# A change to a kernel

A Trainium2 kernel in raw Bass. Each change is traced through the code before it is run; then its result is given, and at the end why.

## The inputs

From the reference program:

~~~python
D_MODEL = 1024
BATCH = 1
SEQ = 256
DEPTH = 2
CHUNK = 64
Q_BLOCK = 128
MEM_LEN = 256
GMLP_BLOCK = 128
A_GROUPS = 4
A_CH = 128
A_WIDTH = A_GROUPS * A_CH
B_HEADS = 4
B_HEAD_DIM = 128
B_WIDTH = B_HEADS * B_HEAD_DIM
C_HEADS = 4
C_QK_DIM = 64
C_V_DIM = 2 * C_QK_DIM
C_WIDTH = C_HEADS * C_V_DIM
D_GROUPS = 8
D_WIDTH = 512
CONV_W = 3
EVEN_IN = 2 * A_WIDTH + 3 * B_WIDTH + B_HEADS
ODD_IN = 2 * (2 * C_HEADS * C_QK_DIM) + C_WIDTH + 3 * D_WIDTH
EVEN_MIX = A_WIDTH + B_WIDTH
ODD_MIX = C_WIDTH + D_WIDTH
M_HEADS = 4
M_HEAD_DIM = D_MODEL // M_HEADS
D_FF = 2816
N_EXPERTS = 8
TOP_K = 2
D_FF_EXPERT = 3584
REL_BUCKETS = 32
REL_MAX_DIST = 128
EPS = 1e-6
N_EVEN = (DEPTH + 1) // 2
N_ODD = DEPTH // 2
HEAD_DIM = 128
RET_HEADS = D_MODEL // (2 * HEAD_DIM)
RET_DK = HEAD_DIM
RET_DV = HEAD_DIM
HGRN_HEADS = D_MODEL // (2 * HEAD_DIM)
HGRN_DK = HEAD_DIM
HGRN_DV = HEAD_DIM
RET_WIDTH = RET_HEADS * RET_DV
HGRN_WIDTH = HGRN_HEADS * HGRN_DV
RET_QK_W = RET_HEADS * RET_DK
def setup_inputs(seed=0):
    out = dict(first_inputs(seed))
    for name, value in second_inputs(seed + 1).items():
        if name != "x":
            out[name + "_2"] = value
    return out
def setup_inputs(seed=0):
    import zlib
    import numpy as np
    out = dict(_drawn_inputs(seed))
    spreads = {}
    factors = {'norm_mem_q': 3.057,
     'norm_mem_kv': 3.335,
     'diff_lambda_q1': 5.048,
     'ret_norm_w_2': 8.0,
     'hgrn_norm_w_2': 8.0,
     'hgrn_lb_logits_2': 8.0,
     'norm1_w_2': 5.809,
     'norm2_w_2': 6.62,
     'ada_b_2': 3.301,
     'conv_b_2': 34.26,
     'final_norm_w_2': 7.366}
    for name, (base, spread) in spreads.items():
        noise = np.random.default_rng([zlib.crc32(name.encode()), seed]).standard_normal(out[name].shape)
        drawn = base * np.exp(spread * noise) if base else spread * noise
        out[name] = __import__('jax').numpy.asarray(drawn.astype(out[name].dtype))
    for name, factor in factors.items():
        out[name] = (out[name] * factor).astype(out[name].dtype)
    return out
~~~

## The kernel

This version passes the check below. Parts that the changes do not touch are left out, as marked.

~~~python
from contextlib import ExitStack
import math
import numpy as np
import concourse.bass as bass
from concourse import mybir
ACT = mybir.ActivationFunctionType
ALU = mybir.AluOpType
F32 = mybir.dt.float32
F32R = mybir.dt.float32r
I32 = mybir.dt.int32
AX = mybir.AxisListType
P = 128
D = 1024
KB = D // P
S = 256
NT = S // P
# ... lines 17 to 21 left out
NE = 8
# ... lines 23 to 87 left out
    before = len(units)
# ... lines 89 to 146 left out
class Groups:
# ... lines 148 to 158 left out
    def bank(self, key, i=0):
        return self.at[key, i][0]
# ... lines 161 to 170 left out
    def filled(self, ins, key, i=0):
        ins.then_inc(self.full[self.at[key, i][0]], 1)
    def drained(self, ins, key, i=0):
        ins.then_inc(self.free[self.at[key, i][0]], 1)
def build(nc, w, out):
    ctx = ExitStack()
    with ctx:
# ... lines 178 to 195 left out
        Z, Z_r = sb_both("Z", [P, 11 * 1024])
# ... lines 197 to 201 left out
        tiny = sb("tiny", [P, 256])
        cnt_i = sb("cnt_i", [P, 1], I32)
        line = sb("line", [H, SPAN])
        bank = [ctx.enter_context(nc.psum_tensor(f"bank{i}", [P, 512], F32)) for i in range(8)]
# ... lines 206 to 216 left out
        def zs(i, n=1):
            return Z[:, i * 1024:(i + n) * 1024]
# ... lines 219 to 221 left out
        def tny(n):
            a = tiny[:, tcur[0]:tcur[0] + n]
# ... lines 224 to 233 left out
        rcol = tny(4).rearrange("p (i t) -> p i t", i=2)
        hcol = tny(8)
        lg, selr, comb, pos = (tny(16).rearrange("p (t e) -> p t e", t=2) for _ in range(4))
# ... lines 237 to 247 left out
        G = Groups(psum_full, psum_free)
# ... lines 249 to 266 left out
        PER = dict(sq=8, sqa=1, rc=1, hrc=1, xn=8, xh=8, xl=0, mh=8, ml=8, fa=1, fb=1, fc=1, wf=1, wfh=1, vsq=1, vss=1, vrm=1, vn=1, ya=4, ws0=1,
# ... lines 268 to 270 left out
                   wu=0, whi=0, wlo=0, mp=1, mq=1, lb1=1, lb2=1, r1=1, r2=1, rt=1, kq=1, dc=0, ac=0)
        sems = {k: sem("s_" + k) for k in PER}
        ABSENT = {"sq": (7,), "sqa": (7, 8), "rc": (7,), "xn": (7,)}
        def W(eng, name, inst, k=1):
            inst -= sum(i < inst for i in ABSENT.get(name, ()))
            eng.wait_ge(sems[name], PER[name] * inst + k)
# ... lines 277 to 359 left out
        for k, n in (("rl", 1), ("nrm6", 1), ("hm", 4), ("rp", 1)):
# ... lines 361 to 534 left out
        def _(pe):
# ... lines 536 to 578 left out
            def proj_f(nm, j, key, x_hi=xh, x_lo=xl, have=(ready, ready), order=range(KB), between=None, paired=False):
                if paired:
# ... lines 581 to 584 left out
                    for m in range(2):
                        G.filled(done[m], key, 4 * j + m)
                for m in range(2 if paired else 0, 4):
# ... lines 588 to 593 left out
                    G.filled(block_products(bank[G.bank(key, i)][:, 0:S], hi, lo, x_hi, x_lo, have_hi, have_lo, order),
                             key, i)
            def proj_in_two(nm, key, have, order, between):
                have_hi, have_lo = have
                for half in range(2):
                    for m in range(4):
# ... lines 600 to 614 left out
                        if half:
                            G.filled(mm, key, m)
            def proj_t(nm, j, x_hi=xh, x_lo=xl, between=None):
                for q in range(4):
# ... lines 619 to 621 left out
                    for k in range(2):
                        kb = 2 * q + k
                        c = slice(k * 512, (k + 1) * 512)
                        for t in range(NT):
# ... lines 626 to 630 left out
                            if kb == KB - 1:
                                G.filled(mm, nm, 2 * j + t)
# ... lines 633 to 636 left out
            def norm_sums(i):
# ... lines 638 to 642 left out
                for n, kb in enumerate([0] + list(range(first, KB))):
                    if n:
                        W(pe, "sq", i, kb + 1)
                    for t in range(NT):
                        mm = pe.matmul(bank[G.bank(key)][:, t:t + 1], sqb(i, kb)[:, t * P:(t + 1) * P], ones[:, 0:1],
                                       start=(n == 0 and t == 0), stop=(kb == KB - 1), skip_group_check=True)
                G.filled(mm, key)
            def norm_spread(i):
# ... lines 651 to 654 left out
                W(pe, "rc", i)
                for t in range(NT):
                    mm = pe.matmul(bank[G.bank(key)][:, t * P:(t + 1) * P], rcol[:, i % 2, t:t + 1].to_broadcast([P, P]),
                                   ident, start=True, stop=True)
                G.filled(mm, key)
# ... lines 660 to 665 left out
            def head_norm_sums(i, sq):
                key = f"hn{i}"
                G.wait_free(pe, key)
                for h in range(H):
                    W(pe, "hsq", i, h + 1)
                    for t in range(NT):
# ... lines 672 to 674 left out
                G.filled(mm, key)
            def head_norm_spread(i):
                W(pe, "hrc", i)
                for g in range(2):
                    key = f"hb{i}"
                    G.wait_free(pe, key, g)
                    for n in range(4):
                        mm = pe.matmul(bank[G.bank(key, g)][:, n * P:(n + 1) * P],
                                       hcol[:, 4 * g + n:4 * g + n + 1].to_broadcast([P, P]), ident, start=True, stop=True)
                    G.filled(mm, key, g)
            def transposes(i, h):
# ... lines 686 to 692 left out
                G.filled(mm, key, h)
            def pv(i, h, v):
# ... lines 695 to 700 left out
                G.filled(mm, key, h)
            def ffn(i, ni, inst):
                norm(ni)
                have_hi, have_lo = split_ready(inst)
                for j in range(FB // 2):
                    key = f"ffn{i}.gu{j}"
                    for f in range(2):
                        if j == 0 and f == 0:
# ... lines 709 to 713 left out
                            G.filled(done[1], key, 0)
# ... lines 715 to 721 left out
                        G.filled(mm, key, f)
# ... lines 723 to 741 left out
                for d in range(KB):
                    for q in range(2):
                        mm = out_products(d, FB - 2 + q, *last[q])
                    if d % 2:
                        G.filled(mm, key, d // 2)
# ... lines 747 to 754 left out
            G.filled(mm, "f.f")
# ... lines 756 to 760 left out
            G.filled(pe.matmul(bank[G.bank("line")][0:H, 0:SPAN], cols[0:32, COLS["rel"][0]:COLS["rel"][0] + 4],
# ... lines 762 to 765 left out
            for h in range(H):
# ... lines 767 to 775 left out
                G.filled(mm, "f.S", h)
# ... lines 777 to 784 left out
            for g in range(H):
                G.wait_free(pe, "f.gm", g)
                for b in range(NT):
# ... lines 788 to 790 left out
                G.filled(mm, "f.gm", g)
# ... lines 792 to 801 left out
            def mem_attention(l, ni, smi, pvi):
# ... lines 803 to 810 left out
                for h in range(H):
                    key = f"m{l}.S"
                    G.wait_free(pe, key, h)
                    for c in range(2):
                        G.wait_drained(pe, f"m{l}.q", 2 * h + c)
                        G.wait_drained(pe, f"m{l}.k", 2 * h + c)
                    for t in range(2):
                        for c in range(2):
                            mm = pe.matmul(bank[G.bank(key, h)][:, t * S:(t + 1) * S],
                                           qm[:, 2 * h + c, t * P:(t + 1) * P], km[:, 2 * h + c, :],
                                           start=(c == 0), stop=(c == 1))
                    G.filled(mm, key, h)
                for j in range(2):
                    proj_t(f"m{l}.v", j, mh, ml)
                for h in range(H):
                    transposes(pvi, h)
                for h in range(H):
                    if h % 2 == 0:
                        G.wait_drained(pe, f"m{l}.v", h)
                        G.wait_drained(pe, f"m{l}.v", h + 1)
                    key, pT = f"m{l}.pv", PV[pvi][1]
                    G.wait_free(pe, key, h)
                    G.wait_drained(pe, f"m{l}.pT", h)
                    for c in range(2):
                        for kt in range(2):
                            mm = pe.matmul(bank[G.bank(key, h)][:, c * S:(c + 1) * S],
                                           vm[:, kt * D + (2 * h + c) * P:kt * D + (2 * h + c + 1) * P],
                                           pT[:, h, kt, :], start=(kt == 0), stop=(kt == 1))
                    G.filled(mm, key, h)
                have = (lambda kb: W(pe, "xh", SPLIT[f"m{l}.out"], kb + 1),
                        lambda kb: G.wait_drained(pe, f"m{l}.pv", kb // 2))
                for j in range(2):
                    proj_f(f"m{l}.out", j, f"m{l}.res", have=have if j == 0 else (ready, ready))
            mem_attention(0, 2, 1, 1)
            ffn(0, 3, "ffn0")
            norm(4)
            proj_f("o.q", 0, "o.q", have=split_ready("o"), paired=True)
            proj_f("o.k", 0, "o.k")
            pe.wait_ge(tile_in, 16)
            for h in range(H):
                G.wait_free(pe, "o.bm", h)
                G.filled(pe.matmul(bank[G.bank("o.bm", h)][:, 0:S], cst("flip"), tileR[:, h, :],
                                   start=True, stop=True), "o.bm", h)
            def diff_scores(half, key):
                q, k = fm(zs(0)), fm(zs(1))
                for h in range(H):
                    b, r = 2 * half + h // 2, 64 * (h % 2)
                    G.wait_free(pe, key, h)
                    G.wait_drained(pe, "o.q", b)
                    G.wait_drained(pe, "o.k", b)
                    for t in range(2):
                        mm = pe.matmul(bank[G.bank(key, h)][:, t * S:(t + 1) * S],
                                       q[r:r + 64, b, t * P:(t + 1) * P], k[r:r + 64, b, :], start=True, stop=True)
                    G.filled(mm, key, h)
            diff_scores(0, "o.SA")
            proj_t("o.v", 0)
            diff_scores(1, "o.SB")
            proj_f("o.h", 0, "o.h")
            proj_f("o.gb", 0, "o.gb")
            proj_f("o.gc", 0, "o.gc")
            for h in range(H):
                transposes(2, h)
            G.wait_drained(pe, "o.v", 0)
            G.wait_drained(pe, "o.v", 1)
            for h in range(H):
                pv(2, h, lambda kt: zs(2)[:, kt * 512 + h * P:kt * 512 + (h + 1) * P])
            proj_in_two("o.out", "o.res", split_ready("o.out"), (4, 5, 6, 7, 0, 1, 2, 3),
                        lambda m: head_norm_sums(0, zs(6)) if m == 1 else head_norm_spread(0) if m == 3 else None)
            proj_f("o.out", 1, "o.res")
            mem_attention(1, 5, 4, 3)
            def router_rows(kb):
                W(pe, "xn", 6, kb + 1)
                for t in range(2):
                    mm = pe.matmul(bank[G.bank("rl")][:, t * NE:(t + 1) * NE], xg[:, kb, t * P:(t + 1) * P],
                                   col("w_router", kb * NE, NE), start=(kb == 0 and t == 0), stop=(kb == KB - 1),
                                   skip_group_check=True)
                return mm
            def router_transposes(i):
                g, t = divmod(i, 2)
                G.wait_free(pe, "hm", i)
                for k in range(4):
                    mm = pe.transpose(bank[G.bank("hm", i)][:, k * P:(k + 1) * P],
# ... lines 893 to 902 stand in the diff
            keep_busy("nrm6", 1)
            W(pe, "r1", 0)
            G.wait_free(pe, "rp")
            rp = bank[G.bank("rp")]
            pe.matmul(rp[:, 0:NE], cst("before"), selr[:, 0, :], start=True, stop=True)
            pe.matmul(rp[:, NE:2 * NE], cst("before"), selr[:, 1, :], start=True, stop=False)
            pe.matmul(rp[:, NE:2 * NE], ones, selr[:, 0, :], start=False, stop=True)
            pe.matmul(rp[:, 2 * NE:3 * NE], ones, selr[:, 0, :], start=True, stop=False)
            G.filled(pe.matmul(rp[:, 2 * NE:3 * NE], ones, selr[:, 1, :], start=False, stop=True), "rp")
            router_transposes(3)
            keep_busy("nrm6", 1)
            G.wait_drained(pe, "rp")
            def gather(it, m, have=None):
                pe.wait_ge(m["sel"], it * 2 + 2)
                for kb in range(KB):
                    if have:
                        have(kb)
                    for t in range(2):
                        mm = pe.matmul(bank[4 + kb // 4][:, (kb % 4) * CAP:(kb % 4 + 1) * CAP],
                                       hm[:, t, kb * P:(kb + 1) * P], sel_t[:, t, :], start=(t == 0), stop=(t == 1))
                    if kb % 4 == 3:
                        mm.then_inc(m["gat"], 1)
            def hidden_transposes(it, j, m):
                pe.wait_ge(m["h"], it * NGU + j + 1)
                if j >= 2:
                    pe.wait_ge(m["hlo"], it * NGU + j - 1)
                for k in range(2):
                    mm = pe.transpose(bank[4 + j % 2][:, k * CAP:(k + 1) * CAP], sg[0:CAP, j % 2, k * P:(k + 1) * P],
                                      ident[0:CAP, 0:CAP])
                mm.then_inc(m["ht"], 1)
            def scatter(it, m, groups):
                pe.wait_ge(m["tev"], it + 1)
                pe.wait_ge(m["yev"], it * 2 + 2)
                pe.wait_ge(m["ylo"], it * 2 + 2)
                for g in groups:
                    pe.wait_ge(m["scd"], it * 4 + 1 + max(g - 1, 0))
                    for k in range(2):
                        d = 2 * g + k
                        dst = bank[6 + g % 2][:, k * S:(k + 1) * S]
                        pe.matmul(dst, y_hi[:, d * P:(d + 1) * P], selT, start=True, stop=False)
                        mm = pe.matmul(dst, y_lo[:, d * P:(d + 1) * P], selT, start=False, stop=True)
                    mm.then_inc(m["sc"], 1)
            def moe(it, m, ahead, defer):
                pe.wait_ge(m["glo"], it * 2 + 2)
                for j in range(NGU):
                    for q in range(4):
                        pe.wait_ge(m["lo"], (it * NU + j) * 4 + q + 1)
                        lo, hi = quarter(j, q, ring_r), w_hi[q]
                        for k in range(2):
                            kb = 2 * q + k
                            a = slice(kb * CAP, (kb + 1) * CAP)
                            c = slice(k * 512, (k + 1) * 512)
                            mm = products(bank[j % 2][0:CAP, :], GT_hi[:, a], GT_lo[:, a], hi[:, c], lo[:, c],
                                          kb == 0, kb == KB - 1)
                        mm.then_inc(m["used"], 1)
                    if j:
                        hidden_transposes(it, j - 1, m)
                    if defer and j in (1, 2):
                        scatter(it, m, range(2 * j - 2, 2 * j))
                    if j == 4:
                        pe.wait_ge(m["scd"], it * 4 + (4 if defer else 1))
                        pe.wait_ge(m["selc"], it + 1)
                        for t in range(2):
                            pe.transpose(bank[6][0:CAP, t * P:(t + 1) * P], sel_t[:, t, :], ident)
                        for t in range(2):
                            mm = pe.matmul(bank[6][0:CAP, S:S + 1], sel_t[:, t, :], share[:, t:t + 1], start=(t == 0), stop=(t == 1))
                        mm.then_inc(m["tr"], 1)
                for j in range(7):
                    pe.wait_ge(m["hlo"], it * NGU + 2 * j + 2)
                    for q in range(4):
                        fb = 4 * j + q
                        a = slice(fb * CAP, (fb + 1) * CAP)
                        pe.wait_ge(m["lo"], (it * NU + NGU + j) * 4 + q + 1)
                        lo, hi = quarter(NGU + j, q, ring_r), w_hi[q]
                        for h in range(2):
                            c = slice(h * 512, (h + 1) * 512)
                            mm = products(bank[2 + h][0:CAP, :], HE_hi[:, a], HE_lo[:, a], hi[:, c], lo[:, c],
                                          fb == 0, fb == FBE - 1)
                        mm.then_inc(m["used"], 1)
                    if j == 0:
# ... lines 983 to 1007 left out
            for kb in range(KB):
                W(pe, "sq", 8, kb + 1)
                for t in range(NT):
                    mm = pe.matmul(bank[G.bank("nrm8")][:, 2 * t:2 * t + 2], sqb(8, kb)[:, t * P:(t + 1) * P], both[:, kb, :],
                                   start=(kb == 0 and t == 0), stop=(kb == KB - 1), skip_group_check=True)
            G.filled(mm, "nrm8")
            G.wait_free(pe, "spread8")
            W(pe, "rc", 8)
            for t in range(NT):
                pe.matmul(bank[G.bank("spread8")][:, t * P:(t + 1) * P], root78[:, t:t + 1].to_broadcast([P, P]),
                          ident, start=True, stop=True)
            for t in range(NT):
                mm = pe.matmul(bank[G.bank("spread8")][:, S + t * P:S + (t + 1) * P],
                               quad[:, 2 + t:3 + t].to_broadcast([P, P]), ident, start=True, stop=True)
            G.filled(mm, "spread8")
            pe.wait_ge(swap_in, 16)
            for l in range(2):
# ... lines 1025 to 1031 left out
                for i in range(4):
# ... lines 1033 to 1036 left out
                    G.filled(pe.matmul(bank[G.bank(f"b{l}.rot", i)][:, :], swp(LATE, "rot"),
# ... lines 1038 to 1041 left out
                for h in range(H):
# ... lines 1043 to 1045 left out
                    G.filled(pe.matmul(bank[G.bank(key, h)][:, S:S + P], rk[:, h, P:S], rq[:, h, P:S],
                                       start=True, stop=True), key, h)
                def level(lv):
# ... lines 1049 to 1057 left out
                    for t in range(2):
# ... lines 1059 to 1062 left out
                        G.filled(mm, key, t)
                def level_x():
# ... lines 1065 to 1070 left out
                    G.filled(mm, f"b{l}.lvx")
                def linear_pv(key, v, sc):
                    for h in range(H):
# ... lines 1074 to 1080 left out
                        if h % 2:
                            G.filled(mm, key, h // 2)
# ... lines 1083 to 1114 left out
        def _(act):
# ... lines 1116 to 1133 left out
            def root(i):
                key = f"nrm{i}"
                G.wait_full(act, key)
                G.drained(act.activation(rcol[:, i % 2, :], bank[G.bank(key)][:, 0:NT], ACT.Sqrt, scale=1.0 / D, bias=eps),
# ... lines 1138 to 1160 left out
            def evac(key, i, dst, func=ACT.Copy, scale=1.0, width=S, off=0):
                G.wait_full(act, key, i)
                G.drained(act.activation(dst, bank[G.bank(key, i)][:, off:off + width], func, scale=scale), key, i)
# ... lines 1164 to 1181 left out
            def head_root(i):
                key = f"hn{i}"
                G.wait_full(act, key)
                G.drained(act.activation(hcol, bank[G.bank(key)][:, 0:8], ACT.Sqrt, scale=1.0 / P, bias=eps), key)
# ... lines 1186 to 1357 left out
            W(act, "rc", 6)
            high(0, 0, M1, w_full, before_moe, False, range(0, 2))
            for i in range(4):
                evac("hm", i, hm[:, i % 2, (i // 2) * 512:(i // 2 + 1) * 512], scale=rcol[:, 0, i % 2:i % 2 + 1], width=512)
            W(act, "r2", 0, 1)
            act.activation(comb.rearrange("p t e -> p (t e)"), comb.rearrange("p t e -> p (t e)"), ACT.Exp)\
# ... lines 1364 to 1477 left out
        def _(dve):
# ... lines 1479 to 1482 left out
            def modulation():
# ... lines 1484 to 1490 left out
                ins = dve.scalar_tensor_tensor(out=prod, in0=prod, scalar=1.0, in1=c_act[:, :], op0=ALU.mult, op1=ALU.mult,
# ... lines 1492 to 1506 left out
            def add_squares(i, kbs):
                for kb in kbs:
                    W(dve, "sq", i, kb + 1)
                    ins = dve.tensor_tensor(sqb(i, 0), sqb(i, 0), sqb(i, kb), ALU.add)
# ... lines 1511 to 1514 left out
            def norm_column(i):
                G.wait_drained(dve, f"nrm{i}")
                dve.reciprocal(rcol[:, i % 2, :], rcol[:, i % 2, :]).then_inc(sems["rc"], 1)
            def norm_apply(i, src=xT, dst=xn, hold=False):
# ... lines 1519 to 1526 left out
                if not hold:
                    G.drained(dve.memset(tiny[:, 255:256], 0.0), key)
            def norm(i, src=xT, dst=xn):
                norm_column(i)
                norm_apply(i, src, dst)
            def x_low(inst, base=None):
                for kb in range(KB):
                    W(dve, "xh", SPLIT[inst], kb + 1)
                    hi = XH[:, kb, :].bitcast(F32)
                    if base is None:
                        ins = dve.tensor_tensor(xn_r[:, kb, :], xn[:, kb, :], hi, ALU.subtract)
                    else:
                        ins = dve.scalar_tensor_tensor(out=xn_r[:, kb, :], in0=xn[:, kb, :],
# ... lines 1540 to 1553 left out
            def evac(key, i, dst, width=S):
                G.wait_full(dve, key, i)
                G.drained(dve.tensor_copy(dst, bank[G.bank(key, i)][:, 0:width]), key, i)
            def residual(key, gate=None, blocks=range(8)):
                for m in blocks:
                    G.wait_full(dve, key, m)
                    b = bank[G.bank(key, m)][:, 0:S]
                    if gate is None:
                        ins = dve.tensor_tensor(xT[:, m, :], b, xT[:, m, :], ALU.add)
                    else:
                        ins = dve.scalar_tensor_tensor(out=xT[:, m, :], in0=b, scalar=modc[:, gate + m:gate + m + 1],
                                                       in1=xT[:, m, :], op0=ALU.mult, op1=ALU.add)
                    G.drained(ins, key, m)
            def row_max(i, bias, after=None):
                key, Pb = SM[i]
                for h in range(H):
                    G.wait_full(dve, key, h)
                    src = bank[G.bank(key, h)][:, :].rearrange("p (t k) -> p t k", t=2)
                    if bias is not None:
                        G.drained(dve.tensor_tensor(Pb[:, h, :, :], src, bias(h), ALU.add), key, h)
# ... lines 1574 to 1579 left out
            def normalise(i, pvi, biased, final=True, heads=range(H)):
                key, Pb = SM[i]
                for h in heads:
                    W(dve, "sexp", i, h + 1)
                    dlink(dve.reciprocal(rinv[:, 2 * h:2 * h + 2], rsum[:, 2 * h:2 * h + 2]))
                    for t in range(2):
                        ins = dve.tensor_scalar(Pb[:, h, t, :], Pb[:, h, t, :], rinv[:, 2 * h + t:2 * h + t + 1],
                                                None, ALU.mult)
                        if not biased and t == 0:
                            G.drained(ins, key, h)
# ... lines 1590 to 1609 left out
            G.drained(dve.tensor_scalar(f1, f3, -1.0, None, ALU.mult), "f.f")
            G.wait_drained(dve, "f.f")
            dve.tensor_tensor_scan(f2, cst("ones")[0:H, 0:1].to_broadcast([H, S]), f1, 0.0, ALU.mult, ALU.add)\
# ... lines 1613 to 1617 left out
            G.drained(dve.tensor_copy(line[:, :], bank[G.bank("line")][0:H, 0:SPAN]), "line")
# ... lines 1619 to 1625 left out
            norm_column(1)
# ... lines 1627 to 1640 left out
            for g in range(H):
# ... lines 1642 to 1645 left out
                for b in range(NT):
                    ins = dve.scalar_tensor_tensor(out=yg[:, b * P:(b + 1) * P],
                                                   in0=bank[G.bank("f.gm", g)][:, b * P:(b + 1) * P],
                                                   scalar=col("v_gain", g), in1=bs, op0=ALU.mult, op1=ALU.add)
                G.drained(ins, "f.gm", g)
# ... lines 1651 to 1653 left out
            for h in range(H):
                W(dve, "xh", SPLIT["f.out"], 5 + h)
                G.drained(dve.tensor_tensor(xn_r[:, 4 + h, :], bank[G.bank("f.pv", h)][:, 0:S],
# ... lines 1657 to 1688 left out
            def mem_attention(l, ni, smi, pvi):
# ... lines 1690 to 1707 left out
                for h in range(H):
                    W(dve, "xh", SPLIT[f"m{l}.out"], 2 * h + 2)
                    G.drained(dve.tensor_tensor(xn_r[:, 2 * h:2 * h + 2, :].rearrange("p a b -> p (a b)"),
# ... lines 1711 to 1725 left out
            def ffn(i, ni, inst, base=None, gate=None):
# ... lines 1727 to 1731 left out
                def hidden(fb):
# ... lines 1733 to 1737 left out
                    G.drained(dve.tensor_tensor(h_raw[:, fb, :], bank[G.bank(key, f)][:, S:2 * S], sg[:, f, :],
# ... lines 1739 to 1771 left out
                for g in range(4):
# ... lines 1773 to 1775 left out
                    if gate is None:
                        ins = dve.tensor_tensor(xT[:, 2 * g:2 * g + 2, :], b[:, :].rearrange("p (a s) -> p a s", a=2),
                                                xT[:, 2 * g:2 * g + 2, :], ALU.add)
                    else:
                        for k in range(2):
                            m = 2 * g + k
                            ins = dve.scalar_tensor_tensor(out=xT[:, m, :], in0=b[:, k * S:(k + 1) * S],
                                                           scalar=modc[:, gate + m:gate + m + 1], in1=xT[:, m, :],
                                                           op0=ALU.mult, op1=ALU.add)
                    G.drained(ins, key, g)
# ... lines 1786 to 1798 left out
            for h in range(H):
                G.wait_full(dve, "o.bm", h)
                b = bank[G.bank("o.bm", h)]
                dve.tensor_tensor(BM[:, h, 0, 0:P], b[:, P:S], cst("chunk_mask")[:, P:2 * P], ALU.add)
                G.drained(dve.tensor_tensor(BM[:, h, 1, :], b[:, 0:S], cst("chunk_mask"), ALU.add), "o.bm", h)
            for h in range(H):
                G.wait_drained(dve, "o.bm", h)
            dlink(dve.memset(tiny[:, 255:256], 0.0))
            bias = lambda h: BM[:, h, :, :]
            row_max(2, bias)
            for h in range(H):
                normalise(2, 2, True, final=False, heads=[h])
                low(rows=False)
            for t in range(2):
                evac("o.v", t, zs(2)[:, t * 512:(t + 1) * 512], 512)
            row_max(3, bias, after=lambda h: low(h // 2, rows=False))
            for h in range(H):
                normalise(3, 2, True, final=False, heads=[h])
                W(dve, "p", 1, h + 1)
                dve.scalar_tensor_tensor(out=SM[3][1][:, h, :, :], in0=SM[3][1][:, h, :, :], scalar=lam[:, 5:6],
                                         in1=SM[2][1][:, h, :, :], op0=ALU.mult, op1=ALU.add)\
                    .then_inc(sems["pc"], 1)
                low(h // 2)
            low(4)
            y4, o4 = fm(zs(5)), fm(zs(3))
            for m in range(4):
                G.wait_full(dve, "o.gc", m)
                G.wait_drained(dve, "o.h", m)
                G.wait_drained(dve, "o.gb", m)
                G.drained(dve.tensor_tensor(y4[:, m, :], bank[G.bank("o.gc", m)][:, 0:S], o4[:, m, :], ALU.mult),
                          "o.gc", m)
                G.wait_drained(dve, "o.gc", m)
                dlink(dve.tensor_scalar(o4[:, m, :], y4[:, m, :], col("conv_w", 8 + m), None, ALU.mult))
                for k, name in ((1, 4), (2, 0)):
                    dlink(dve.scalar_tensor_tensor(out=o4[:, m, k:S], in0=y4[:, m, 0:S - k],
                                                   scalar=col("conv_w", name + m), in1=o4[:, m, k:S],
                                                   op0=ALU.mult, op1=ALU.add))
                dve.tensor_tensor(o4[:, m, :], o4[:, m, :], fm(zs(4))[:, m, :], ALU.mult).then_inc(sems["yd"], 1)
                low(rows=False)
            rows_low("o.out", zs(3), 4)
            def head_scaled(i, pvkey, Y, gain, gate=None, pair=2):
                for h in range(H):
                    a = slice(h * S, (h + 1) * S)
                    W(dve, "hsq", i, h + 1)
                    b = bank[G.bank(pvkey, h // pair)][:, (h % pair) * S:(h % pair + 1) * S]
                    if gate is None:
                        ins = dve.tensor_scalar(Y[:, a], b, gain(h), None, ALU.mult)
                    else:
                        ins = dve.scalar_tensor_tensor(out=Y[:, a], in0=b, scalar=gain(h), in1=gate[:, a],
                                                       op0=ALU.mult, op1=ALU.mult)
                    if h % pair == pair - 1:
                        G.drained(ins, pvkey, h // pair)
            def head_column(i):
                G.wait_drained(dve, f"hn{i}")
                dve.reciprocal(hcol, hcol).then_inc(sems["hrc"], 1)
            def head_normed(i, Y):
                for h in range(H):
                    a = slice(h * S, (h + 1) * S)
                    key, g = f"hb{i}", h // 2
                    G.wait_full(dve, key, g)
                    b = bank[G.bank(key, g)][:, (h % 2) * S:(h % 2 + 1) * S]
                    dve.tensor_tensor(Y[:, a], Y[:, a], b, ALU.mult).then_inc(sems["y"], 1)
                    if h % 2:
                        W(dve, "y", i, h + 1)
                        G.drained(dve.memset(tiny[:, 255:256], 0.0), key, g)
            head_scaled(0, "o.pv", zs(10), lambda h: subl[:, h:h + 1], pair=1)
            head_column(0)
            for h in range(H):
                G.wait_drained(dve, "o.pv", h)
            head_normed(0, zs(10))
            rows_low("o.out", zs(10), 0, 4)
            for m in range(4):
                low()
                residual("o.res", blocks=[m])
            mem_low(1)
            g7 = col("norm_final", 0, 8)
            dlink(dve.tensor_scalar(gA, modc[:, 8:16], 1.0, None, ALU.add))
            dlink(dve.tensor_tensor(gA, gA, col("norm1", 0, 8), ALU.mult))
            dlink(dve.tensor_tensor(gain78, gA, g7, ALU.mult))
            dve.memset(both[:, :, 0], 1.0)
            dlink(dve.tensor_tensor(both[:, :, 1], g7, g7, ALU.mult))
            for m in range(4, 8):
# ... lines 1881 to 1893 stand in the diff
            dlink(dve.tensor_tensor(eq, other, me, ALU.is_equal))
            dlink(dve.tensor_tensor(eq, eq, first, ALU.mult))
# ... lines 1896 to 1906 stand in the diff
                dlink(dve.tensor_tensor(comb2, comb2, sel2, ALU.mult))
                dlink(dve.tensor_reduce(den, comb, AX.X, ALU.add))
                dlink(dve.reciprocal(den, den))
                for t in range(2):
                    dlink(dve.tensor_scalar(comb[:, t, :], comb[:, t, :], den[:, t:t + 1], None, ALU.mult))
            G.wait_full(dve, "rp")
            rp = bank[G.bank("rp")]
            dlink(dve.tensor_copy(pos.rearrange("p t e -> p (t e)"), rp[:, 0:2 * NE]))
            dlink(dve.tensor_reduce(cntf[:, 0:1], rp[:, 2 * NE:3 * NE], AX.X, ALU.max))
            G.drained(dve.tensor_copy(cnt_i[:, :], cntf[:, 0:1]), "rp")
            def select(it, e, r, m):
                slots = cst("iota")[:, 0:CAP] if r is None else cst("iota")[:, bass.ds(r * CAP, CAP)]
                for t in range(2):
                    dve.tensor_scalar(sel_t[:, t, :], slots, pos[:, t, bass.ds(e, 1)], selr[:, t, bass.ds(e, 1)],
                                      ALU.is_equal, ALU.mult).then_inc(m["sel"], 1)
            def low_tokens(it, m, halves=range(2)):
                for b in halves:
                    a = slice(4 * b * CAP, 4 * (b + 1) * CAP)
                    dve.wait_ge(m["gev"], it * 2 + b + 1)
                    dve.tensor_tensor(GT_lo[:, a], bank[4 + b][:, 0:4 * CAP], GT_hi[:, a].bitcast(F32), ALU.subtract)\
                        .then_inc(m["glo"], 1)
            def expert_low(it, u, m, quarters=range(4)):
                for q in quarters:
                    dve.wait_ge(m["hi"], (it * NU + u) * 4 + q + 1)
                    dve.tensor_tensor(quarter(u, q, ring_r), quarter(u, q),
                                      w_hi[q].bitcast(F32), ALU.subtract).then_inc(m["lo"], 1)
            def add_scattered(it, m, groups):
                for g in groups:
                    dve.wait_ge(m["sc"], it * 4 + g + 1)
                    dve.tensor_tensor(xT[:, 2 * g:2 * g + 2, :],
                                      bank[6 + g % 2][:, :].rearrange("p (a s) -> p a s", a=2),
                                      xT[:, 2 * g:2 * g + 2, :], ALU.add).then_inc(m["scd"], 1)
            def moe(it, e, m, ahead, defer):
                dve.tensor_copy(share.unsqueeze(2), comb[:, :, bass.ds(e, 1)]).then_inc(m["selc"], 1)
                for u in range(NU):
                    if u < NU - 1:
                        expert_low(it, u + 1, m)
                    elif ahead:
                        expert_low(it + 1, 0, m)
                    if u < NGU:
                        dve.wait_ge(m["silu"], it * NGU + u + 1)
                        dve.tensor_tensor(sg[0:CAP, u % 2, :], bank[u % 2][0:CAP, S:2 * S], sg[0:CAP, u % 2, :],
                                          ALU.mult).then_inc(m["h"], 1)
                    if 0 < u <= NGU:
                        a = slice(2 * (u - 1) * CAP, 2 * u * CAP)
                        dve.wait_ge(m["hev"], it * NGU + u)
                        dve.tensor_tensor(HE_lo[:, a], bank[4 + (u - 1) % 2][:, 0:2 * CAP],
                                          HE_hi[:, a].bitcast(F32), ALU.subtract).then_inc(m["hlo"], 1)
                    if defer and u in (1, 2):
                        add_scattered(it, m, range(2 * u - 2, 2 * u))
                    if u == NGU + 1:
                        dve.wait_ge(m["tr"], it + 1)
                        if ahead:
                            select(it + 1, e + 1, None, m)
                    if u == NGU + 3 and ahead:
                        low_tokens(it + 1, m)
                for b in range(2):
                    a = slice(b * 512, (b + 1) * 512)
                    dve.wait_ge(m["yev"], it * 2 + b + (3 if defer else 1))
                    dve.scalar_tensor_tensor(out=y_lo[:, a], in0=bank[2 + b][0:CAP, :], scalar=slot_share,
                                             in1=y_hi[:, a].bitcast(F32), op0=ALU.mult, op1=ALU.subtract)\
                        .then_inc(m["ylo"], 1)
                if not defer:
                    add_scattered(it, m, range(4))
            dve.memset(tiny[:, 255:256], 0.0).then_inc(M1["scd"], 1)
            select(0, 0, None, M1)
            expert_low(0, 0, M1, range(0, 2))
            low_tokens(0, M1, range(0, 1))
            expert_low(0, 0, M1, range(2, 3))
            low_tokens(0, M1, range(1, 2))
            expert_low(0, 0, M1, range(3, 4))
            shares()
            G.wait_drained(dve, "rp")
            most = dve.value_load(cnt_i[0:1, 0:1])
            dve.tensor_scalar(selT, const[0:CAP, 0:S], 0.0, None, ALU.mult).then_inc(M1["tev"], 1)
            dve.tensor_scalar(y_hi, const[0:CAP, 0:D], 0.0, None, ALU.mult).then_inc(M1["yev"], 2)
            dve.tensor_scalar(y_lo, const[0:CAP, 0:D], 0.0, None, ALU.mult).then_inc(M1["ylo"], 2)
            with dve.Fori(0, NE - 1) as e:
                moe(e, e, M1, True, True)
            moe(NE - 1, NE - 1, M1, False, True)
            add_scattered(NE, M1, range(4))
            with dve.If(most > CAP):
                dve.wait_ge(M1["scd"], 4 * (NE + 1) + 1)
                dve.memset(tiny[:, 255:256], 0.0).then_inc(M2["scd"], 1)
# ... lines 1991 to 2002 left out
            G.drained(dve.tensor_tensor(m8, sums[:, :, 1], r7, ALU.mult), "nrm8")
# ... lines 2004 to 2007 left out
            dve.tensor_tensor(root78, m8, r7, ALU.mult).then_inc(sems["rc"], 1)
            def final_rows(kbs):
                for kb in kbs:
                    ins = dve.scalar_tensor_tensor(out=xT[:, kb, :], in0=xT[:, kb, :], scalar=col("norm_final", kb),
                                                   in1=bank[G.bank("spread8")][:, S:2 * S], op0=ALU.mult, op1=ALU.mult)
                    if kb == KB - 1:
                        G.drained(ins, "spread8")
            dve.wait_ge(swap_in, 16)
            dve.wait_ge(lmask_in, 16)
            for l in range(2):
# ... lines 2018 to 2041 left out
                dve.memset(tiny[:, 255:256], 0.0).then_inc(sems["z1"], 1)
# ... lines 2043 to 2047 left out
                dve.memset(tiny[:, 255:256], 0.0).then_inc(sems["kq"], 1)
# ... lines 2049 to 2059 left out
                for h in range(H):
                    G.wait_full(dve, f"b{l}.rk", h)
                    G.drained(dve.tensor_scalar(fm(zs(1))[:, h, :], bank[G.bank(f"b{l}.rk", h)][:, 0:S],
# ... lines 2063 to 2067 left out
                def level_exponents(lv):
                    if lv == 8:
                        b4, e4 = fm(z), fm(E)
                        end = lambda c: b4[:, :, 64 * c + 63:64 * c + 64].to_broadcast([P, H, 64])
# ... lines 2072 to 2080 left out
                    ref = b0[:, :, m - 1:m].to_broadcast([P, 4 * S // (2 * m), m])
# ... lines 2082 to 2095 left out
                def level_scores(lv):
                    if lv == 0:
                        for t in range(2):
                            key = f"b{l}.lv0"
                            G.wait_full(dve, key, t)
                            G.drained(dve.tensor_tensor(sc[:, :, 256 * t:256 * t + P], bank[G.bank(key, t)][:, :].rearrange(
                                "p (h i) -> p h i", h=H), lmask[:, 0:P].unsqueeze(1).to_broadcast([P, H, P]), ALU.mult), key, t)
                        return
                    if lv == 8:
                        G.wait_full(dve, f"b{l}.lvx")
                        G.drained(dve.tensor_copy(sc[:, :, P:2 * P], bank[G.bank(f"b{l}.lvx")][:, :].rearrange(
                            "p (h i) -> p h i", h=H)), f"b{l}.lvx")
                        return
                    for t in range(2):
                        key = f"b{l}.lv{lv}"
                        G.wait_full(dve, key, t)
                        msk = lmask[:, lv * P:(lv + 1) * P].bitcast(I32).unsqueeze(1).to_broadcast([P, H, P])
                        G.drained(dve.copy_predicated(sc[:, :, 256 * t:256 * t + P], msk, bank[G.bank(key, t)][:, :]
# ... lines 2114 to 2117 left out
                for i in range(2):
                    x4 = fm(zs(i))
                    tmp = fm(zs(7))
                    for g in range(2):
                        G.wait_full(dve, f"b{l}.rot", 2 * i + g)
                        G.drained(dve.tensor_tensor(
                            tmp[:, 2 * g:2 * g + 2, :],
                            bank[G.bank(f"b{l}.rot", 2 * i + g)][:, :].rearrange("p (a s) -> p a s", a=2),
                            sinb.unsqueeze(1).to_broadcast([P, 2, S]), ALU.mult), f"b{l}.rot", 2 * i + g)
                    dlink(dve.tensor_tensor(x4, x4, cosb.unsqueeze(1).to_broadcast([P, H, S]), ALU.mult))
# ... lines 2128 to 2133 left out
                for h in range(H):
# ... lines 2135 to 2138 left out
                    G.drained(dve.tensor_tensor(mhf[:, h * 384 + S:(h + 1) * 384], b[:, S:S + P], dec[:, h, 0:P],
# ... lines 2140 to 2260 left out
~~~

## The check

Each version is built for the chip and then run in the instruction-level simulator with its race detector on. The run must end, and the outputs must be finite and agree with the reference within bounds. A version can fail by a data race, a semaphore race, a deadlock, NaN or inf, wrong values, a read of memory that it has not written, or a refusal by the build. The simulator fills memory that was never written with NaN and refuses most reads of bytes that still belong to an earlier tile.

## Change 1, to the kernel above

~~~diff
--- before.py
+++ after.py
@@ -893,10 +893,10 @@
                                       xg[:, 4 * g + k, t * P:(t + 1) * P], ident)
                 G.filled(mm, "hm", i)
             G.wait_free(pe, "rl")
-            for kb in range(KB - 1):
-                router_rows(kb)
+            for kb in range(KB):
+                mm = router_rows(kb)
+            G.filled(mm, "rl")
             norm_sums(6)
-            G.filled(router_rows(KB - 1), "rl")
             for i in range(3):
                 router_transposes(i)
             G.wait_drained(pe, "nrm6")
@@ -1881,13 +1881,10 @@
                 residual("o.res", blocks=[m])
                 low()
             mem_attention(1, 5, 4, 3)
-            norm_column(6)
-            W(dve, "rc", 6)
             G.wait_full(dve, "rl")
-            G.drained(dve.tensor_tensor(lg, bank[G.bank("rl")][:, 0:2 * NE].rearrange("p (t e) -> p t e", t=2),
-                                        rcol[:, 0, :].unsqueeze(2).to_broadcast([P, NT, NE]), ALU.mult), "rl")
+            G.drained(dve.tensor_copy(lg, bank[G.bank("rl")][:, 0:2 * NE].rearrange("p (t e) -> p t e", t=2)), "rl")
             G.wait_drained(dve, "rl")
-            eq, gt = (zs(8)[:, 128 * i:128 * (i + 1)].rearrange("p (t e j) -> p t e j", t=2, e=NE) for i in range(2))
+            eq, gt = (zs(2)[:, 128 * i:128 * (i + 1)].rearrange("p (t e j) -> p t e j", t=2, e=NE) for i in range(2))
             me = lg.unsqueeze(3).to_broadcast([P, NT, NE, NE])
             other = lg.unsqueeze(2).to_broadcast([P, NT, NE, NE])
             first = cst("tri").rearrange("p (e j) -> p e j", e=NE).unsqueeze(1).to_broadcast([P, NT, NE, NE])
@@ -1896,11 +1893,14 @@
             dlink(dve.tensor_tensor(gt, other, me, ALU.is_gt))
             dlink(dve.tensor_tensor(gt, gt, eq, ALU.add))
             dlink(dve.tensor_reduce(selr, gt, AX.X, ALU.add))
+            sel2, comb2 = selr.rearrange("p t e -> p (t e)"), comb.rearrange("p t e -> p (t e)")
+            dve.tensor_scalar(sel2, sel2, 2.0, None, ALU.is_lt).then_inc(sems["r1"], 1)
+            norm_column(6)
             dlink(dve.tensor_reduce(top, lg, AX.X, ALU.max))
             dlink(dve.tensor_tensor(comb, lg, top.unsqueeze(2).to_broadcast([P, NT, NE]), ALU.subtract))
-            dve.memset(tiny[:, 255:256], 0.0).then_inc(sems["r2"], 1)
-            sel2, comb2 = selr.rearrange("p t e -> p (t e)"), comb.rearrange("p t e -> p (t e)")
-            dve.tensor_scalar(sel2, sel2, 2.0, None, ALU.is_lt).then_inc(sems["r1"], 1)
+            W(dve, "rc", 6)
+            dve.tensor_tensor(comb, comb, rcol[:, 0, :].unsqueeze(2).to_broadcast([P, NT, NE]), ALU.mult)\
+                .then_inc(sems["r2"], 1)
             W(dve, "r1", 0)
             def shares():
                 W(dve, "rt", 0)
~~~

### Trace

1. The diff, hunk by hunk.
 - Hunk 1 (PE): all 8 `router_rows` run first, then `G.filled(mm, "rl")`, then `norm_sums(6)`. It touches banks `rl` and `nrm6`, and, among other semaphores, xn, sqa and sq.
 - Hunk 2 (DVE): `norm_column(6)` and `W(dve, "rc", 6)` leave the front. `lg` becomes a plain copy of the `rl` bank, [P,2,8]. `eq, gt` move from `zs(8)` to `zs(2)`, 256 columns.
 - Hunk 3 (DVE): `sel2` with its r1 increment moves up and `norm_column(6)` follows it. `comb` is multiplied by `rcol` after the subtraction, and that product carries the r2 increment. The memset that carried r2 is gone.

2. PE accumulation in `rl`. For kb = 0, t = 0 the flag is `start=(kb == 0 and t == 0)`, which clears the bank bits. t = 1 writes columns 8 to 15 with the bits clear and so overwrites. kb = 1..7 add. kb = 4 waits xn instance 6 for count 5, and kb = 7 waits for count 8. The loop makes 16 matmuls and `mm` is the last of them. The Trainium skill's PSUM page says `first_mm` clears only its own bank's bits on the quadrants it writes. Does `norm_sums(6)` clear them? Its start goes to `G.bank("nrm6")`, a separate unit from `rl` in `("rl", 1), ("nrm6", 1), ("hm", 4), ("rp", 1)`. It now starts after the whole `rl` group in any case, so the partial sums stand.

3. Does signalling on the last matmul cover all 16? The Trainium skill's TensorE page states that matmuls start and complete in program order, so it does. The number of `full` increments for `rl` is still one, and `nrm6` still gets one from `norm_sums`. If both keys shared a bank number, the generation order would matter, but both are open together in the passing order as well (rows 0..6, sums, row 7). They are therefore distinct banks, and swapping their fills changes no per-bank count.

4. Can the new order lock up?
 - PE: rl rows need xn 6, then the rl fill. `norm_sums(6)` needs sqa 6, sq 6 and a free bank. Then come three `hm` transposes, `wait_drained "nrm6"`, `keep_busy`, `W(pe, "r1", 0)` and `rp`.
 - DVE: rl full, drain, comparisons, r1, nrm6 drained, rc, r2, rp full.
 - ACT: `root(6)` needs nrm6 full, then waits rc 6, then evacuates `hm`, then waits r2.
 - DVE waits for rl, which PE fills before anything DVE gives later. r1 no longer depends on nrm6. nrm6 drained needs PE's sums and ACT's root; neither, in the printed lines, waits for r1 or rc.
 - PE's `router_transposes(3)` needs `hm` space after `rp` is filled. ACT evacuates after rc 6, and DVE raises rc after nrm6 drained, without needing PE past r1. No cycle shows.

5. Did DVE's dropped early wait protect DVE work that feeds sq 6 or xn 6? Any such work lies inside or before `mem_attention(1, 5, 4, 3)`, which is issued first in both versions. The rl wait was also present before and already needed xn 6 at count 8. This closes on queue order.

6. `lg`: the copy reads 16 PSUM fp32 columns and writes fp32 SBUF. That is one PSUM input, viewed as [P,2,8] on both sides, so it is legal. `G.wait_drained(dve, "rl")` makes `lg` complete before `me` and `other` are read.

7. Numbers. `rcol` after the reciprocal is 1/rms per token, positive. A positive factor per token changes neither `is_gt` nor the argmax order. Near-ties merged by rounding could differ, but the raw values are the finer ones and `first` breaks exact ties. `comb = (lg - top) * r` equals `lg*r - top*r` up to rounding. So Exp sees the same argument, at most 0, with no overflow. The renormalisation in `shares()` is unchanged. One printed reader of scaled `lg` existed, the `comb` subtraction, and it is compensated.

8. `selr` and r1. `tensor_reduce(selr, …)` is inside `dlink`, so `sel2` reads finished data. `sel2, comb2` are defined before their new first use, and `shares` still finds `comb2`. r1 gets one increment, on the tensor_scalar itself. PE's wait for 1 therefore means the 0/1 mask has landed. DVE's own `W(dve, "r1", 0)` stays ahead of `select`. Between them `norm_column`, the `top` reduce and the `comb` subtraction do not touch `selr`.

9. `rcol`. `norm_column(6)` waits for nrm6 drained (ACT's sqrt written), then the reciprocal increments rc. `W(dve, "rc", 6)`: ABSENT 7 subtracts nothing for instance 6, so the wait is for 7, as before. The product reads `rcol` after that wait. The vector page warns that a same-engine read after write is not safe on the drain alone; here the wait exists. ACT's `hm` evacuation only reads `rcol`, alongside DVE's read.

10. `comb` and r2. The subtraction is inside `dlink`, so the in-place product reads complete data. r2 gets one increment at the product's completion, and ACT's `W(act, "r2", 0, 1)` then allows Exp. No DVE access to `comb` follows until `shares()` waits rt. The removed memset carried only r2, and its single increment has been replaced.

11. `eq, gt` in `zs(2)`: do older users remain? In the odd layer it held `o.v`, read by `pv(2, …)`, which PE issues before `mem_attention(1)`. Any memory-attention operand there was consumed by PE before rl rows 6. PE completes in order, so rl full covers those reads. The move is needed because squares for norm 6 may still be live in `zs(8)` once the nrm6 wait is later; the new slot avoids that if `sqb(6, kb)` is not there. The definitions of `sqb`, `xg` and `hm` are left out.

12. Do later users of `zs(2)` arrive too soon? The last read of `gt` is the `selr` reduce, linked, before `sel2` and before the rc 6 increment. ACT's `W(act, "rc", 6)` precedes both `high(0, 0, M1, …)` and the `hm` evacuations. Even if `hm` or `w_hi` occupied `zs(2)`, ACT's writes come after. If `xg` occupied it, transposes issued after the `rl` fill could read overwritten data; the line that would settle that is left out. A DMA prefetch into it is likewise not shown. The printed lines give no conflict.

13. Is `zs(2)` legal as an operand? The slice is columns 2048..2303 of Z, 128 columns each, reshaped to 2·8·8 = 128. All operands are [P, …] from partition 0, so both inputs begin in one quadrant. No new space is taken.

14. Weighing. Counts for rl, nrm6, r1, r2 and rc are preserved, every new read has a wait, and the arithmetic is equivalent. The riskiest new access is `eq, gt` in `zs(2)`. It is closed before by `G.wait_full(dve, "rl")` and after by the linked `selr` reduce ahead of rc; what stays open is only the unseen placement of `xg`, `sqb` and prefetched weights. The forecast is a pass.

Verdict before the run: it passes the check (chance of passing: 80 in 100).

### Result

The version passed the check.

## Why change 1 passed

A near version failed with a data race:

~~~text
RaceCondition: Single-core race (core 0)
WRITE(Z) without proper synchronization with prior op READ(Z) which is PE instruction #4518, but this WRITE is only synchronized with PE instructions through #4517.
Prior Instruction I-6577 :  PE Matmult wait:S[s_sqa]>=7 out=[dt.float32@bank4_set:[[512, 128], [1, 1]]] in=[dt.float32@const_set+128:[[1089, 128], [1, 1]], dt.float32@Z_set+8192:[[11264, 128], [1, 128]]] start_tensor_calc=True stop_tensor_calc=False tile_size=(128, 128) tile_position=(0, 0) 
[cut]
~~~

From that version to this one:

~~~diff
--- before.py
+++ after.py
@@ -1885,5 +1885,5 @@
             G.drained(dve.tensor_copy(lg, bank[G.bank("rl")][:, 0:2 * NE].rearrange("p (t e) -> p t e", t=2)), "rl")
             G.wait_drained(dve, "rl")
-            eq, gt = (zs(8)[:, 128 * i:128 * (i + 1)].rearrange("p (t e j) -> p t e j", t=2, e=NE) for i in range(2))
+            eq, gt = (zs(2)[:, 128 * i:128 * (i + 1)].rearrange("p (t e j) -> p t e j", t=2, e=NE) for i in range(2))
             me = lg.unsqueeze(3).to_broadcast([P, NT, NE, NE])
             other = lg.unsqueeze(2).to_broadcast([P, NT, NE, NE])
~~~

The riskiest place is the scratch for `eq, gt`. The near version kept it in `zs(8)`. Its message names a PE matmul waiting `S[s_sqa]>=7`, reading `Z_set+8192` with ones from `const` and start true. Offset 8192 is 8 * 1024, so this is the first matmul of `norm_sums(6)` reading `sqb(6, 0)`. The write is ordered with PE only through #4517, and the read is #4518. The write is likely the `is_equal` into `eq`, the first write to `zs(8)` after the `rl` wait.

Change 1 makes that gap. `G.filled(mm, "rl")` now fires before `norm_sums(6)`, and `norm_column(6)` has moved below the comparisons, so `G.wait_full(dve, "rl")` no longer covers the reads of the squares. In the kernel before the change two things did: `norm_column(6)` waits for `nrm6` drained, after ACT waited for it full, and the `rl` fill sat on `router_rows(KB - 1)`, issued after the sums.

With `zs(2)` the comparisons write 256 columns from 2048, away from the square at 8192, so DVE may run beside the sums. The rule comes from the code and the message: a wait covers only PE instructions up to the one that signals. The Trainium skill's in-order completion of matmuls makes that signal cover earlier PE reads.

The trace in hindsight. The forecast was right. Step 11 decided it: it saw that squares for norm 6 may still be live in `zs(8)` and that the move avoids them, but left this conditional because `sqb` is not printed. The message confirms the place: offset 8192 is `zs(8)`.

Step 7 is false in "One printed reader of scaled `lg` existed": `is_equal`, `is_gt` and the `top` reduce read it too. A positive factor per token leaves the comparisons the same and scales `top`, so the conclusion stands.

Steps 11 and 12 rested on left-out lines for older users of `zs(2)`, for `xg` and for prefetches. The pass settles these for the simulated check only; a chip was not run.

To carry over. When a completion signal is moved ahead of other reads on the same engine and a later wait is postponed, list which buffers those reads use and check that no writer released by the early signal reuses them as scratch.
